# A change to a kernel

A Trainium2 kernel in raw Bass. Each change is traced through the code before it is run; then its result is given, and at the end why.

## The inputs

From the reference program:

~~~python
D_MODEL = 1024
BATCH = 1
SEQ = 256
DEPTH = 2
GRID_W = 64
CTX_LEN = 256
EPS = 1e-6
ROPE_BASE = 10000.0
F32 = jnp.float32
ML_HEADS = 4
ML_QK = 128
ML_V = 256
ML_CHUNK = 64
ML_QKW = ML_HEADS * ML_QK
ML_W = ML_HEADS * ML_V
SSD_HEADS = 16
SSD_P = 64
SSD_N = 64
SSD_GROUPS = 2
SSD_HPG = SSD_HEADS // SSD_GROUPS
SSD_CONV = 5
SSD_CHUNK = 64
SSD_W = SSD_HEADS * SSD_P
SSD_GN = SSD_GROUPS * SSD_N
SSD_XBC = SSD_W + 2 * SSD_GN
MLA_HEADS = 8
MLA_NOPE = 64
MLA_ROPE = 32
MLA_V = 64
MLA_Q_RANK = 384
MLA_KV_RANK = 256
MLA_SCALE = (MLA_NOPE + MLA_ROPE) ** -0.5
Q_BLOCK = 128
RW_HEADS = 16
RW_N = 64
RW_DECAY_RANK = 64
RW_A_RANK = 64
RW_GATE_RANK = 128
RW_W = RW_HEADS * RW_N
N_EXPERTS = 16
N_GROUPS = 4
EXPERTS_PER_GROUP = N_EXPERTS // N_GROUPS
TOP_K = 2
EXPERT_FF = 512
AB_SPLITS = (ML_QKW, ML_QKW, ML_W, ML_W, 2 * ML_HEADS, 2 * ML_HEADS, SSD_W, SSD_XBC, 2 * SSD_HEADS)
AB_IN = sum(AB_SPLITS)
AB_OUT = ML_W + SSD_W
MLA_IN = sum(MLA_SPLITS)
RW_IN = sum(RW_SPLITS)
~~~

The reference program's inputs, by name, type and shape:

~~~text
x: float32 [1, 256, 1024]
c: float32 [1, 1024]
ctx: float32 [1, 256, 1024]
c_ctx: float32 [1024]
w_mod: float32 [2, 1024, 6144]
b_mod: float32 [2, 6144]
norm_g: float32 [2, 4, 1024]
ab_w_in: float32 [1, 1024, 5424]
ab_w_out: float32 [1, 2048, 1024]
ml_i_bias: float32 [1, 2, 4]
ml_f_bias: float32 [1, 2, 4]
ml_norm: float32 [1, 1024]
ssd_conv_w: float32 [1, 5, 1280]
ssd_conv_b: float32 [1, 1280]
ssd_dt_bias: float32 [1, 2, 16]
ssd_a_log: float32 [1, 2, 16]
ssd_d: float32 [1, 16]
ssd_norm: float32 [1, 1024]
cd_w_in: float32 [1, 1024, 4128]
cd_w_out: float32 [1, 1536, 1024]
mla_qn: float32 [1, 384]
mla_w_uq: float32 [1, 384, 768]
mla_kvn: float32 [1, 256]
mla_w_ukv: float32 [1, 256, 1024]
rw_mu: float32 [1, 3456]
rw_w0: float32 [1, 2, 1024]
rw_w2: float32 [1, 2, 64, 1024]
rw_a0: float32 [1, 2, 1024]
rw_a2: float32 [1, 2, 64, 1024]
rw_g2: float32 [1, 128, 1024]
rw_kk: float32 [1, 1024]
rw_ka: float32 [1, 1024]
rw_rk: float32 [1, 16, 64]
rw_ln: float32 [1, 1024]
router_w: float32 [1024, 16]
router_bias: float32 [16]
exp_w_gate: float32 [2, 16, 1024, 512]
exp_w_up: float32 [2, 16, 1024, 512]
exp_w_down: float32 [2, 16, 512, 1024]
sh_w_gate: float32 [2, 1024, 512]
sh_w_up: float32 [2, 1024, 512]
sh_w_down: float32 [2, 512, 1024]
~~~

## The kernel

This version passes the check below. Parts that the changes do not touch are left out, as marked.

~~~python
from contextlib import ExitStack
import numpy as np
import concourse.bass as bass
from concourse import mybir
F32 = mybir.dt.float32
F32R = mybir.dt.float32r
ALU = mybir.AluOpType
ACT = mybir.ActivationFunctionType
AX = mybir.AxisListType
P = 128
D = 1024
KD = D // P
NC_, NL = 256, 256
T = NC_ + NL
# ... lines 15 to 24 left out
L = 64
# ... lines 26 to 28 left out
NSLOT = 3
SLOT = 4096
# ... lines 31 to 34 left out
C_MQ, C_MKV, C_MKR, C_R, C_RK, C_RV, C_LOW = 0, 384, 640, 672, 1696, 2720, 3744
# ... lines 36 to 38 left out
VEC, _n = {}, 0
for _name, _k in VEC_PARTS:
    VEC[_name] = _n
    _n += _k
NVEC = _n
NVT = -(-NVEC // P)
# ... lines 45 to 48 left out
def constants():
# ... lines 50 to 59 left out
    for st, inc in (((s < t), (s <= t)), ((s > t), (s >= t))):
# ... lines 61 to 69 left out
    one = np.ones((P, 2, 8, L), np.float32)
# ... lines 71 to 73 left out
    rows = NL // 64
# ... lines 75 to 83 left out
        self.known, self.new, self.block = known, {}, 0
# ... lines 85 to 90 left out
    def tick(self, *labels):
        self.n += 1
        for label in map(self.steps.name, labels):
            self.steps.new[label] = [self.name, self.n]
        return 1
    def step(self, ins, *labels):
        ins.then_inc(self.sem, self.tick(*labels))
        self.e.wait_ge(self.sem, self.n)
        return ins
    def wait_ge(self, sem, value):
        if sem is not None and self.waited.get(id(sem), 0) < value:
            self.waited[id(sem)] = value
            self.e.wait_ge(sem, value)
def program(nc, A, out, known):
    steps = Steps(known)
    with ExitStack() as ctx:
        def sb(name, shape):
            return ctx.enter_context(nc.sbuf_tensor(name, shape, F32))
        def semaphore(name):
            return ctx.enter_context(nc.semaphore(name))
        pe_done, act_done = semaphore("tensor_steps_done"), semaphore("scalar_steps_done")
        dve_done, pool_done = semaphore("vector_steps_done"), semaphore("gpsimd_steps_done")
        done = {"pe": pe_done, "act": act_done, "dve": dve_done, "pool": pool_done}
        pe, act, dve, pool = (Engine(n, s, steps) for n, s in done.items())
        sp = Engine("sp", None, steps)
        def at(label):
            name, value = steps.known.get(steps.name(label), (None, 0))
            return done.get(name), value
        weights_landed = [semaphore(f"weights_landed_{i}") for i in range(NSLOT)]
        loads_landed, tokens_landed = semaphore("loads_landed"), semaphore("tokens_landed")
# ... lines 121 to 124 left out
        loads = [0]
        def load(eng, dst, src):
            eng.dma_start(dst, src).then_inc(loads_landed, 16)
            loads[0] += 16
        def loads_done(e):
            e.e.wait_ge(loads_landed, loads[0])
        ident, ones, blockones = sb("ident", [P, P]), sb("ones", [P, P]), sb("blockones", [P, P])
        stackid = sb("stackid", [P, 64])
        vec = sb("vec", [P, NVT * P])
# ... lines 134 to 141 left out
        scratch = sb("scratch", [P, T])
# ... lines 143 to 148 left out
        ring = sb("ring", [P, NSLOT, SLOT])
# ... lines 150 to 158 left out
        ps = [banks[:, i, :] for i in range(8)]
        def region(at, *shape, rows=P):
            n = int(np.prod(shape))
            assert at + n <= 35000
            return shaped(arena[0:rows, at:at + n], shape)
# ... lines 164 to 171 left out
        pieces, piece_at = [], {}
        def piece(key, w, r0, kt, c0, n):
            piece_at[key] = len(pieces)
            pieces.append((w[r0:r0 + kt * P, c0:c0 + n].rearrange("(k p) n -> p k n", p=P), kt, n))
# ... lines 176 to 185 left out
        for i, (key, c_) in enumerate(widest):
# ... lines 187 to 192 left out
        def shared(l):
            piece(("sh", l, 0), A["sh_w_gate"][l], 0, 8, 0, 512)
            piece(("sh", l, 1), A["sh_w_up"][l], 0, 8, 0, 512)
            piece(("sh", l, 2), A["sh_w_down"][l], 0, 4, 0, 1024)
        def n_blocks(l):
            tokens = T if l == 0 else NL
            return NE + 2 * tokens // BLOCK - 1
        shared(0)
# ... lines 201 to 210 stand in the diff
        def slot_view(i, kt, n):
            return ring[:, i % NSLOT, 0:kt * n].rearrange("p (k n) -> p k n", k=kt)
        def weights(key):
            i = piece_at[key]
            _, kt, n = pieces[i]
            pe.wait_ge(weights_landed[i % NSLOT], 16 * (i // NSLOT + 1))
            return slot_view(i, kt, n)
        issued = [0]
        def stream_weights(last):
            while issued[0] <= min(last + NSLOT, len(pieces) - 1):
                i = issued[0]
                if i >= NSLOT:
                    sp.wait_ge(*at(("let go", i - NSLOT)))
                src, kt, n = pieces[i]
                nc.sync.dma_start(slot_view(i, kt, n), src).then_inc(weights_landed[i % NSLOT], 16)
                issued[0] += 1
        def let_go(key):
            return ("let go", piece_at[key])
        blocks = [0]
        def block(pe_=None, act_=None, dve_=None, pool_=None, sp_=None, last=None):
            blocks[0] += 1
            steps.block = blocks[0]
            with nc.Block(no_gpsimd_drain=True) as b:
# ... lines 234 to 255 left out
                def _(e):
# ... lines 257 to 261 left out
                    if loads[0]:
                        e.wait_ge(loads_landed, loads[0])
        def bank(tag, j):
            if j >= 8:
                pe.wait_ge(*at((tag, "read", j - 8)))
            return ps[j % 8]
# ... lines 268 to 271 left out
        def mms(o, pairs, first=True, last=True):
            for n, (a, b) in enumerate(pairs):
                m = nc.tensor.matmul(o, a, b, start=first and n == 0, stop=last and n == len(pairs) - 1)
            return m
        def col(name, i):
            return vec[:, VEC[name] + i:VEC[name] + i + 1]
# ... lines 278 to 290 left out
        class Norm:
# ... lines 292 to 298 left out
            def square(self, e, k, src):
                e.wait_ge(*at((self.tag, "summed", k - self.rooms)))
                o = self.sq[:, k % self.rooms, 0:src.shape[-1]]
                if e is act:
                    nc.scalar.activation(o, src, ACT.Square).then_inc(act_done, act.tick((self.tag, "square", k)))
# ... lines 304 to 313 left out
            def take_root(self):
                act.wait_ge(*at((self.tag, "summed", self.n - 1)))
                nc.scalar.activation(self.root, self.sums[:, 0:self.quarter], ACT.Sqrt, bias=epsc[:],
                                     scale=1.0 / self.dim).then_inc(act_done, act.tick((self.tag, "root")))
            def invert(self):
                dve.wait_ge(*at((self.tag, "root")))
# ... lines 320 to 341 left out
        def load_all():
            xin = region(0, TT, D)
            rows = region(4096, NVT, P)
            def sp_():
                nc.sync.dma_start(ident[:], A["ident"]).then_inc(tokens_landed, 16)
                for tt in range(2):
                    nc.sync.dma_start(xin[:, tt, :], A["ctx"][0, tt * P:(tt + 1) * P, :]).then_inc(tokens_landed, 16)
                    nc.sync.dma_start(xin[:, 2 + tt, :], A["x"][0, tt * P:(tt + 1) * P, :]).then_inc(tokens_landed, 16)
                stream_weights(-1)
# ... lines 351 to 369 left out
            def pool_():
                nc.gpsimd.memset(silc[:], 0.0).then_inc(pool_done, pool.tick("silc cleared"))
                nc.gpsimd.memset(ones[:], 1.0).then_inc(pool_done, pool.tick("ones"))
                nc.gpsimd.memset(epsc[:], EPS).then_inc(pool_done, pool.tick("epsc"))
# ... lines 374 to 410 left out
                    nc.vector.tensor_copy(vec[:, t * P:t * P + n], ps[(4, 6, 7)[t]][:, 0:n]).then_inc(dve_done, dve.tick(("load", "read", t)))
# ... lines 412 to 447 left out
        def modulation():
            rows = region(30000, 4, 512)
            def pe_():
                row_sums(0, 0, ps[1])
                norm_u.spread_out()
                for m in range(1, 5):
                    if m < 4:
                        row_sums(0, m, ps[1 + m])
                    turn_row(0, m - 1, rows[:, m - 1], ps[0])
# ... lines 457 to 481 left out
            def sp_():
                stream_weights(piece_at[("x", 2)] - NSLOT)
                nc.sync.dma_start(h_saved, h[:]).then_inc(h_saved_done, 16)
                stream_weights(piece_at[("mod", 0, 3)])
# ... lines 486 to 491 left out
            def pe_(self):
                self.pe_first(len(self.ms))
                self.pe_rest(len(self.ms))
# ... lines 495 to 507 left out
            def act_(self):
                for i in range(len(self.ms)):
                    self.act_piece(i)
# ... lines 511 to 514 left out
            def dve_(self):
                dve.wait_ge(*at(("turned", 1, self.ms[-1])))
                for r0, r1, dst in self.dst:
                    add_bias(1, r0, r1, dst, self.turned)
        def modulated(norm, a, shift, dst, c0=0, sp_=None):
            def pe_():
                norm.spread_out()
            def act_():
                norm.take_root()
                shift_tiles(norm, dst, shift, c0)
            def dve_():
                norm.invert()
                scale_tiles(norm, dst, h, lambda k, s: moda[:, a, k, s:s + 1], c0)
            block(pe_, act_, dve_, None, sp_)
        def residual_modulated(r, v, y, a, shift, dst, c0=0, beside=None, sp_=None):
            def pe_():
                r.spread_out()
                if beside:
                    beside.pe_()
                for k in range(KD):
                    v.sum_quarters(k)
                v.spread_out()
            def act_():
                r.take_root()
                if beside:
                    beside.act_()
                for k in range(KD):
                    act.wait_ge(*at(("h", k)))
                    v.square(act, k, h[:, k, c0:T])
                v.take_root()
                shift_tiles(v, dst, shift, c0)
# ... lines 546 to 558 left out
            def pool_():
                nc.gpsimd.memset(m_rw, 0.0).then_inc(pool_done, pool.tick("router cleared"))
# ... lines 561 to 589 left out
        def parts_of(j):
            key, _ = split_jobs[j]
            high, low = rooms_of_parts[key[0] == "z"][j % 2]
# ... lines 593 to 604 left out
        def split_low(j, *also):
            high, low = parts_of(j)
# ... lines 607 to 615 left out
        def project_gates():
            def pe_():
# ... lines 618 to 622 left out
                for j in range(N_GATE_JOBS):
                    o = bank("pg", 1 + j)
                    high, low = parts_of(j)
# ... lines 626 to 634 left out
                    else:
                        pe.wait_ge(*at(("w low", j)))
                        pairs = []
# ... lines 638 to 641 left out
            def act_():
                split_high(0)
                split_high(1)
                act.wait_ge(h_saved_done, 16)
                for k in range(KD):
                    nc.scalar.activation(u_high[:, k, :], a_u_plain[:, k, :], ACT.Copy).then_inc(act_done, act.tick(("u high", k)))
                for j in range(2, N_GATE_JOBS + 2):
                    split_high(j)
# ... lines 650 to 662 left out
            def pool_():
                nc.gpsimd.memset(a_xbc[:, :, :, 0:2], 0.0).then_inc(pool_done, pool.tick())
                nc.gpsimd.memset(a_xbc[:, :, :, 258:260], 0.0).then_inc(pool_done, pool.tick())
                nc.gpsimd.memset(a_zero_row, 0.0).then_inc(pool_done, pool.tick("zero row"))
                nc.gpsimd.memset(a_v[:, :, :, MLV:MLV + 1], 1.0).then_inc(pool_done, pool.tick())
                for j in range(N_GATE_JOBS + 2):
                    split_low(j, *([("pg", 0)] if j == 1 else []))
            def sp_():
# ... lines 671 to 717 left out
        def project_rest():
# ... lines 719 to 722 left out
            raw, dt, la, dt_rows = a_gates[:, 2, :], tmp32[4], tmp32[5], tmp32[6]
# ... lines 724 to 783 left out
            jobs = [(key, f) for key in ("q", "k", ("v", 0), ("v", 1), ("o", 0), ("o", 1), ("z", 0), ("z", 1)) for f in range(4)]
            def pe_():
                for j, (key, f) in enumerate(jobs):
                    J = N_GATE_JOBS + j
                    high, low = parts_of(J)
                    pe.wait_ge(*at(("w low", J)))
                    if key[0] == "v":
                        for tt in range(TT):
# ... lines 792 to 794 left out
                            c, pairs = slice(tt * P, tt * P + P), []
# ... lines 796 to 860 left out
            def pool_():
                for j in range(N_GATE_JOBS + 2, len(split_jobs)):
                    split_low(j)
# ... lines 864 to 995 left out
            def sp_():
                sp.wait_ge(h_saved_done, 16)
                load(nc.sync, h[:], h_saved)
# ... lines 999 to 1016 left out
            def act_():
                nc.scalar.activation(head_sums, head_sums, ACT.Sqrt, bias=epsc[:], scale=1.0 / MLV).then_inc(act_done, act.tick("head roots"))
                act.wait_ge(*at("head inverses"))
                for j in range(1, 16, 2):
                    x, inv = head_tile(j)
                    nc.scalar.activation(x, x, ACT.Copy, scale=inv).then_inc(act_done, act.tick(("normed", j)))
                beside.act_()
# ... lines 1024 to 1064 left out
            def act_():
                for j in range(0, 16, 2):
                    read(act, lambda o, i: nc.scalar.activation(o, i, ACT.Copy), j)
            def dve_():
                for j in range(1, 16, 2):
                    read(dve, nc.vector.tensor_copy, j)
# ... lines 1071 to 1103 left out
            def act_():
                for it in range(n):
                    hd, d, _, _ = head(it)
                    if it >= 3:
                        act.wait_ge(*at(("y", it - 3)))
                    act.wait_ge(*at(("masked", it)))
                    exponentials(it, d, weights_of[it % 3], ps[it % 4], masked[:, it % 2],
                                 lambda s: c_b[:, d, s, d * SSH + hd:d * SSH + hd + 1])
# ... lines 1112 to 1146 left out
            def pe_():
                beside.pe_first(2)
                for k in range(8):
                    norm.sum_quarters(k)
                norm.spread_out()
                beside.pe_rest(2)
# ... lines 1153 to 1182 left out
        def out_projection(l, mix, kt, c0, y, w_at, norm_y):
# ... lines 1184 to 1189 left out
            def pe_():
                for t in range(16):
                    j, q = divmod(t, 4)
                    pe.wait_ge(*at(("w low", t)))
                    for f in range(2):
                        c = slice(f * P, (f + 1) * P)
                        pairs = []
# ... lines 1197 to 1229 left out
            def pool_():
                for t in range(16):
                    pool.wait_ge(*at(("w high", t)))
                    nc.gpsimd.tensor_tensor(w_low[:, t % 2], landed(t), whole(w_high[:, t % 2]), ALU.subtract).then_inc(pool_done, pool.tick(("w low", t), *((let_go(("out", l, t // 4)),) if t % 4 == 3 else ())))
            def dve_():
                for k in range(8, kt):
                    dve.wait_ge(*at(("mix high", k)))
                    vsub(mix_low[:, k, :], mix[:, k, :], whole(mix_high[:, k, :])).then_inc(dve_done, dve.tick(("mix low", k)))
                for j in range(8):
                    dve.wait_ge(*at(("op", j)))
                    nc.vector.tensor_copy(y[:, j, c0:T], ps[j][:, 0:T - c0]).then_inc(dve_done, dve.tick(("op", "read", j)))
# ... lines 1241 to 1253 left out
            def act_():
                for j in range(0, 8, 2):
                    act.wait_ge(*at(("op", j)))
                    nc.scalar.activation(y[:, j, c0:T], ps[j][:, 0:n], ACT.Copy).then_inc(act_done, act.tick(("op", "read", j)))
                    act.wait_ge(*at(("op", "read", j)))
                    norm_y.square(act, j, y[:, j, c0:T])
            def dve_():
                for j in range(1, 8, 2):
                    dve.wait_ge(*at(("op", j)))
                    dve.step(nc.vector.tensor_copy(y[:, j, c0:T], ps[j][:, 0:n]), ("op", "read", j))
                    norm_y.square(dve, j, y[:, j, c0:T])
# ... lines 1265 to 1286 left out
        def moe_block(l, c0, next_norm=None):
# ... lines 1288 to 1319 left out
            def sp_():
# ... lines 1321 to 1596 left out
            def route_slots():
# ... lines 1598 to 1602 left out
                J = n // BLOCK - 1
# ... lines 1604 to 1631 left out
            def dve_():
                one = nc.vector.scalar_tensor_tensor
# ... lines 1634 to 1671 left out
                for t in range(nt):
                    dve.wait_ge(*at(("y root", t)))
                    dve.step(nc.vector.reciprocal(roots[:, t:t + 1], roots[:, t:t + 1]))
                    dve.step(nc.vector.tensor_scalar(m_ysh[:, t, :], m_ysh[:, t, :], roots[:, t:t + 1], None, ALU.mult), ("y scaled", t))
                for s, c, ci in segments(c0):
                    dve.wait_ge(*at(("y turned", ci.stop // P - 1)))
                    for k in range(KD):
                        y = ps[4 * (ci.start // 256) + k // 2][:, 256 * (k % 2):256 * (k % 2) + 256]
                        one(h[:, k, c], y, moda[:, 3, k, s:s + 1], h[:, k, c], ALU.mult, ALU.add).then_inc(dve_done, dve.tick("h", ("h", s, k)))
# ... lines 1681 to 1683 left out
            def finish_rows():
                one, o = nc.vector.scalar_tensor_tensor, m_yg
                for half in range(2):
                    dve.wait_ge(*at(("gain", half)))
                for t in range(nt):
                    dve.wait_ge(*at(("y", t)))
                    vmul(o[:, t, 0, :], m_ysh[:, t, :], m_gain).then_inc(dve_done, dve.tick(("y gained", t)))
                    dve.wait_ge(*at(("y root", t)))
                    dve.step(nc.vector.reciprocal(roots[:, t:t + 1], roots[:, t:t + 1]), ("y gained", t))
                    for half in range(2):
                        c = slice(512 * half, 512 * half + 512)
                        one(o[:, t, 0, c], o[:, t, 0, c], roots[:, t:t + 1], m_htok[:, t, c], ALU.mult, ALU.add).then_inc(
                            dve_done, dve.tick(("out", t, half)))
            def pool_():
# ... lines 1698 to 1712 left out
            block(pe_, act_, dve_, pool_, sp_)
        def router_tables():
            sp.wait_ge(*at("router cleared"))
            load(nc.sync, m_rw[:, :, 0:NE], A["router_w"].rearrange("(k p) e -> p k e", p=P))
            load(nc.sync, m_bias, A["router_bias"].rearrange("(o e) -> o e", o=1).to_broadcast([P, NE]))
            load(nc.sync, m_before, A["before"])
# ... lines 1719 to 1728 stand in the diff
        b_u = region(28416, KD, T)
        n_q, n_kv = region(5376, 3, NL), region(6144, 2, T)
        n_kr = region(7168, 2, T)
        n_uq, n_ukv = region(8192, 3, AH, HD + ROPE), region(11264, 2, D)
# ... lines 1733 to 1741 left out
        def project_mla():
            i_kv = piece_at["mkv"]
            def pe_():
                w = weights("mq")
                for f in range(3):
                    mms(ps[f][:, 0:NL], [(w[:, k, f * P:(f + 1) * P], b_u[:, k, lat]) for k in range(KD)]).then_inc(pe_done, pe.tick(("q", f), *((let_go("mq"),) if f == 2 else ())))
                w = weights("mkv")
                for f in range(2):
                    mms(ps[3 + f], [(w[:, k, f * P:(f + 1) * P], b_u[:, k, :]) for k in range(KD)]).then_inc(pe_done, pe.tick(("kv", f)))
# ... lines 1751 to 1754 left out
                m.then_inc(pe_done, pe.tick("kr", let_go("mkv")))
                for k in range(3):
                    norm_q.sum_quarters(k)
                for k in range(2):
                    norm_kv.sum_quarters(k)
            def pool_():
                _, kt, n = pieces[i_kv]
                pool.wait_ge(weights_landed[i_kv % NSLOT], 16 * (i_kv // NSLOT + 1))
                swap(n_krs, slot_view(i_kv, kt, n)[:, :, 256:288], pool, "kr swapped")
                pool.wait_ge(loads_landed, loads[0] + 16 * 8)
                for k in range(3):
                    swap(n_uq[:, k, :, HD:HD + ROPE], n_uq[:, k, :, NOPE:HD], pool, "uq swapped")
            def act_():
                for f in range(3):
                    act.wait_ge(*at(("q", f)))
                    nc.scalar.activation(n_q[:, f, :], ps[f][:, 0:NL], ACT.Copy).then_inc(act_done, act.tick(("q copied", f)))
# ... lines 1771 to 1774 left out
                    norm_kv.square(act, f, n_kv[:, f, :])
            def dve_():
                for f in range(2):
                    dve.wait_ge(*at(("kv", f)))
                    nc.vector.tensor_copy(n_kv[:, f, :], ps[3 + f]).then_inc(dve_done, dve.tick(("kv copied", f)))
                dve.wait_ge(*at("kr"))
                dve.wait_ge(loads_landed, loads[0] + 16 * 8)
                r, r2 = slice(64, 96), slice(96, 128)
                nc.vector.tensor_copy(n_kr[r, 0, 0:NC_], ps[5][r, 0:NC_]).then_inc(dve_done, dve.tick())
                vmul(n_kr[r, 0, lat], ps[5][r, lat], b_rope[r, 0, :]).then_inc(dve_done, dve.tick())
                dve.step(vmul(n_kr[r, 1, lat], ps[5][r2, lat], b_rope[r2, 1, :]))
                vadd(n_kr[r, 0, lat], n_kr[r, 0, lat], n_kr[r, 1, lat]).then_inc(dve_done, dve.tick())
            def sp_():
                load(nc.sync, b_rope[64:96], A["rope"])
                load(nc.sync, b_rope[96:128], A["rope"])
                for k in range(3):
# ... lines 1791 to 1797 stand in the diff
            def pe_():
                norm_q.spread_out()
                norm_kv.spread_out()
            def act_():
                norm_q.take_root()
                norm_kv.take_root()
            def dve_():
                norm_q.invert()
                norm_kv.invert()
                for norm, x, n, gain in ((norm_q, n_q, 3, "mla_qn"), (norm_kv, n_kv, 2, "mla_kvn")):
                    norm.spread_landed(dve)
                    for k in range(n):
                        nc.vector.scalar_tensor_tensor(x[:, k, :], x[:, k, :], col(gain, k), norm.inv, ALU.mult,
                                                       ALU.mult).then_inc(dve_done, dve.tick())
            block(pe_, act_, dve_)
        def attention_heads():
# ... lines 1814 to 1816 left out
            def pe_():
                for pair in range(AH // 2):
                    for hd in (2 * pair, 2 * pair + 1):
                        if hd >= 4:
                            pe.wait_ge(*at(("q read", hd - 4)))
                        mms(ps[hd % 4][:, 0:NL], [(n_uq[:, k, hd, :], n_q[:, k, :]) for k in range(3)]).then_inc(pe_done, pe.tick(("q", hd)))
# ... lines 1823 to 1829 left out
                for tt in range(TT):
                    pe.wait_ge(*at(("v read", tt - 2)))
                    mms(ps[6 + tt % 2], [(n_kv[:, k, tt * P:(tt + 1) * P], ukv[:, k, :, 64:128]) for k in range(2)]).then_inc(pe_done, pe.tick(("v", tt)))
            def dve_():
                one = nc.vector.scalar_tensor_tensor
                for hd in range(AH):
# ... lines 1836 to 1838 left out
                    one(t, o[r, 0:NL], ASCALE, b_rope[r, 0, :], ALU.mult, ALU.mult).then_inc(dve_done, dve.tick())
                    dve.step(one(n_qh[r, hd, :], o[r2, 0:NL], ASCALE, b_rope[r2, 1, :], ALU.mult, ALU.mult), ("q read", hd))
                    vadd(n_qh[r, hd, :], n_qh[r, hd, :], t).then_inc(dve_done, dve.tick())
            def act_():
                for hd in range(AH):
                    act.wait_ge(*at(("k", hd // 2)))
                    rows = slice(64 * (hd % 2), 64 * (hd % 2) + 64)
                    nc.scalar.activation(n_kh[0:64, hd, :], ps[4 + hd // 2 % 2][rows, :], ACT.Copy).then_inc(act_done, act.tick(("k read", hd)))
# ... lines 1847 to 1849 left out
            def pool_():
                for hd in range(AH):
                    nc.gpsimd.tensor_copy(n_kh[r, hd, :], n_kr[r, 0, :]).then_inc(pool_done, pool.tick())
            block(pe_, act_, dve_, pool_)
        def attention():
# ... lines 1855 to 1858 left out
            def pe_():
                def scores(j):
                    hd, jt = job(j)
                    pe.wait_ge(*at(("P", j - 2)))
                    mms(ps[j % 2], [(n_qh[0:HD, hd, jt * P:(jt + 1) * P], n_kh[0:HD, hd, :])]).then_inc(pe_done, pe.tick(("scores", j)))
# ... lines 1864 to 1920 left out
            block(pe_, act_, dve_)
        def project_rwkv():
            raw = region(32512, 2, 2, 258)
            tmp = region(33544, T)
# ... lines 1925 to 1943 stand in the diff
                return slot_view(i, *pieces[i][1:])[:, :, f * P:(f + 1) * P]
# ... lines 1945 to 1954 stand in the diff
                    act.wait_ge(weights_landed[i % NSLOT], 16 * (i // NSLOT + 1))
                    act.wait_ge(*at(("rw", j - 2)))
                    nc.scalar.activation(w_high[:, j % 2], landed(j), ACT.Copy).then_inc(act_done, act.tick(("w high", j)))
# ... lines 1958 to 1961 left out
                for j, (_, _, dst, _) in enumerate(jobs):
                    if j + 2 < len(jobs):
                        split_high(j + 2)
# ... lines 1965 to 1979 stand in the diff
                    s = slice(1, 2) if dst.shape[-1] == NL else slice(0, 2)
                    x, n = raw[:, j % 2, s], s.stop - s.start
                    t, o = (y.rearrange("p (s t) -> p s t", s=n) for y in (tmp[:, 0:256 * n], dst))
                    one = nc.vector.scalar_tensor_tensor
# ... lines 1984 to 1997 stand in the diff
                                     start=True, stop=True)
            return m
        def make_pick(pick):
# ... lines 2001 to 2043 stand in the diff
                flat = arena[:, 24064 + a:24064 + a + 8 * L] if d == 0 else ringflat[:, a:a + 8 * L]
                return flat.rearrange("p (h t) -> p h t", t=L)
            s = {n_: at(i) for i, n_ in enumerate(
                ("a0", "a1", "r0", "r1", "vt", "Ot", "RB", "RK", "D", "Dt", "D2", "D2t", "T", "S", "A", "t", "Pinv", "AK", "bt", "kt"))}
            s.update(b=s["A"], k=s["t"])
            s.update(D4=s["D"], D4t=s["Dt"], D8t=s["D2t"], N=s["D"], V1=s["D2"], V2=s["D2t"], V3=s["Dt"], U=s["D2t"])
            s["W"] = (scratch[:] if d == 0 else arena[:, 0:512]).rearrange("p (h t) -> p h t", t=L)
# ... lines 2051 to 2062 left out
        st = [staging(0), staging(1)]
        natural = ("a", "b", "k", "r", "S", "Y1", "Y", "z", "za")
        banks_taken, bank_user = [0], [{}, {}]
        def rwkv_round(n, main, front):
# ... lines 2067 to 2090 left out
            def pe_round():
# ... lines 2092 to 2106 left out
                def head(n_, pairs, d, p, hf):
                    for q, (a, b) in enumerate(pairs):
                        rows = half(d, hf, a)
# ... lines 2110 to 2118 left out
                def both_wide(n_, a, b, left, right):
                    for p in range(8):
                        for d, hf in four:
                            rows = half(d, hf, a)
# ... lines 2123 to 2125 left out
                def each_wide(n_, a, b, left, right, d):
                    for p in range(8):
                        for hf in range(2):
                            rows = half(d, hf, a)
# ... lines 2130 to 2137 left out
                def turned(n_, x):
                    for p in range(8):
                        for d, hf in four:
                            rows = slice(64 * hf, 64 * hf + 64)
                            m = nc.tensor.matmul(view(d, n_)[half(d, hf, n_), p, :], x[d][rows, p, :], ident[rows, rows], start=True, stop=True)
                    m.then_inc(pe_done, pe.tick((n, n_ + " product", 0), (n, n_ + " product", 1)))
                def low_rank(n_, w, x):
                    for p in range(8):
                        for d, hf in ((0, 0), (1, 1), (0, 1), (1, 0)):
                            rows, c = slice(64 * d, 64 * d + 64), first_column(next_seg, j, d)
# ... lines 2148 to 2329 left out
            def dve_round():
# ... lines 2331 to 2416 left out
                if main:
                    for d in range(2):
                        s = now[d]
                        end = s["end"].unsqueeze(2).to_broadcast([P, 8, L])
                        dve.wait_ge(*at_(("S product", d)))
# ... lines 2422 to 2446 left out
        def rwkv_chunks():
            chunks = [(seg, j) for seg in range(2) for j in range(NC_ // L)]
            rounds = [rwkv_round(n, chunks[n - 1] if n else None, chunks[n] if n < len(chunks) else None) for n in range(len(chunks) + 1)]
            def pe_():
                for one in rounds:
                    one[0]()
            def act_():
                for one in rounds:
                    one[1]()
            def dve_():
                for one in rounds:
                    one[2]()
# ... lines 2459 to 2465 stand in the diff
            asum, bonus, sq = (region(24064 + 2048 * i, KD, NL) for i in range(3))
            root, pick = region(30208, NL, rows=16), region(30464, 30)
            def pe_():
                pe.wait_ge(*at("pick"))
                for f in range(KD):
                    pe.wait_ge(*at(("y square", f)))
                    nc.tensor.matmul(ps[7][0:16, 0:NL], pick[:, 14 - 2 * f:30 - 2 * f], sq[:, f, :], start=f == 0,
                                     stop=f == KD - 1).then_inc(pe_done, pe.tick("y sums"))
                for f in range(KD):
                    for d in range(2):
                        j, r = 2 * f + d, slice(64 * d, 64 * d + 64)
                        pe.wait_ge(*at(("rate", j - 6)))
                        mms(ps[j % 6][:, 0:NL], [(b_a2[r, f * P:(f + 1) * P], b_al[r, lat])]).then_inc(pe_done, pe.tick(("rates", j)))
                pe.wait_ge(*at("y inv"))
                for f in range(KD):
                    pe.wait_ge(*at(("rk sum operand", f)))
# ... lines 2482 to 2485 left out
                    spread_heads(o[:, NL:T], f, root).then_inc(pe_done, pe.tick(("ro", f)))
                    pe.wait_ge(*at(("gated", f - 3)))
                    mms(ps[3 + f % 3][:, 0:NL], [(b_g2[:, f * P:(f + 1) * P], b_gl)]).then_inc(pe_done, pe.tick(("gate", f)))
            def act_():
                for f in range(KD):
                    nc.scalar.activation(sq[:, f, :], b_y[:, f, :], ACT.Square).then_inc(act_done, act.tick(("y square", f)))
                act.wait_ge(*at("y sums"))
                nc.scalar.activation(root, ps[7][0:16, 0:NL], ACT.Sqrt, bias=epsc[0:16, :], scale=1.0 / RN).then_inc(act_done, act.tick("y root"))
                for f in range(KD):
                    for d in range(2):
                        j = 2 * f + d
                        act.wait_ge(*at(("rates", j)))
                        nc.scalar.activation((asum, bonus)[d][:, f, :], ps[j % 6][:, 0:NL], ACT.Sigmoid,
                                                      bias=col("rw_a0", 8 * d + f)).then_inc(act_done, act.tick(("rate", j)))
            def dve_():
                one = nc.vector.scalar_tensor_tensor
                dve.step(nc.vector.tensor_scalar(ka2, ka1, 2.0, None, ALU.mult))
                dve.wait_ge(*at("y root"))
                dve.step(nc.vector.reciprocal(root, root), "y inv")
                for f in range(KD):
# ... lines 2506 to 2508 left out
                    dve.step(nc.vector.tensor_scalar(a, a, col("rw_ka", f), ka2[:, f:f + 1], ALU.mult, ALU.add))
                    dve.step(vmul(a, a, b_k[:, f, lat]))
                    dve.step(one(a, a, col("rw_rk", f), b_r[:, f, :], ALU.mult, ALU.mult), ("rk sum operand", f))
                for f in range(KD):
                    dve.wait_ge(*at(("ro", f)))
                    dve.step(vmul(bonus[:, f, :], b_v[:, f, lat], ps[f % 3][:, 0:NL]))
                    dve.step(one(b_y[:, f, :], b_y[:, f, :], col("rw_ln", f), ps[f % 3][:, NL:T], ALU.mult, ALU.mult), ("normed", f))
                    dve.step(vadd(b_y[:, f, :], b_y[:, f, :], bonus[:, f, :]))
                    dve.wait_ge(*at(("gate", f)))
# ... lines 2518 to 2524 stand in the diff
        project_gates()
        project_rest()
        mlstm()
# ... lines 2528 to 2534 left out
        residual_modulated(norm_y, Norm("v", KD, T, D, 14520, 5, 6), a_y, 1, 24, m_v, 0,
                           Beside([9, 10, 11], 1, [(36, 48, mod[:, 36:48])]), router_tables)
        norm_u1 = Norm("u", 2 * KD, T, D, 0, 0, 4)
        moe_block(0, 0, norm_u1)
        modulated(norm_u1, 0, 0, b_u)
        project_mla()
        norm_latents()
# ... lines 2542 to 2548 stand in the diff
        norm_y1 = Norm("y", KD, NL, D, 0, 0, 4)
        out_projection_whole(1, b_mix, 12, NC_, b_out, norm_y1)
        residual_modulated(norm_y1, Norm("v", KD, NL, D, 12288, 5, 6), b_out, 1, 24, m_v, NC_, None, router_tables)
# ... lines 2552 to 2572 left out
~~~

## The check

Each version is built for the chip and then run in the instruction-level simulator with its race detector on. The run must end, and the outputs must be finite and agree with the reference within bounds. A version can fail by a data race, a semaphore race, a deadlock, NaN or inf, wrong values, a read of memory that it has not written, or a refusal by the build. The simulator fills memory that was never written with NaN and refuses most reads of bytes that still belong to an earlier tile.

## Change 1, to the kernel above

~~~diff
--- before.py
+++ after.py
@@ -201,10 +201,12 @@
         w_in1 = A["cd_w_in"][0]
         piece("mq", w_in1, 0, 8, C_MQ, 384)
         piece("mkv", w_in1, 0, 8, C_MKV, 288)
-        for n_, c_ in (("r", C_R), ("rk", C_RK), ("rv", C_RV)):
+        for j in range(2):
+            piece(("rk", j), w_in1, 0, 8, C_RK + j * 512, 512)
+        piece("low", w_in1, 0, 8, C_LOW, 384)
+        for n_, c_ in (("r", C_R), ("rv", C_RV)):
             for j in range(2):
                 piece((n_, j), w_in1, 0, 8, c_ + j * 512, 512)
-        piece("low", w_in1, 0, 8, C_LOW, 384)
         for j in range(4):
             piece(("out", 1, j), A["cd_w_out"][0], 0, 12, j * 256, 256)
         shared(1)
@@ -1719,10 +1721,11 @@
             load(nc.sync, m_rc, A["routing"])
         b_rope = region(0, 2, NL)
         b_rmask = region(512, 2, 6, L)
-        b_restart = region(1280, 2, 8 * L)
-        b_w2, b_a2, b_g2 = region(2304, D), region(3328, D), region(4352, D)
+        b_kk = region(1280, KD, T)
+        ringflat = ring[:].rearrange("p s n -> p (s n)")
+        b_w2, b_a2 = ringflat[:, 10240:10240 + D], ringflat[:, 11264:11264 + D]
+        b_restart, b_g2 = region(15616, 2, 8 * L), region(16640, D)
         b_r, b_k, b_v = region(5376, KD, NL), region(7424, KD, T), region(11520, KD, T)
-        b_kk = region(15616, KD, T)
         b_mix = region(19712, 12, NL)
         b_att, b_y = b_mix[:, 0:4, :], b_mix[:, 4:12, :]
         b_tw, b_al, b_gl = region(22784, T), region(23296, T), region(23808, NL)
@@ -1791,7 +1794,6 @@
                     load(nc.sync, n_uq[:, k, :, 0:HD], A["mla_w_uq"][0][k * P:(k + 1) * P, :].rearrange("p (h x) -> p h x", h=AH))
                 load(nc.sync, n_ukv, A["mla_w_ukv"][0].rearrange("(k p) n -> p k n", p=P))
                 load(nc.sync, b_rmask, A["rmask"])
-                load(nc.sync, b_restart, A["restart"])
             block(pe_, act_, dve_, pool_, sp_, last="mkv")
         norm_q, norm_kv = Norm("nq", 3, NL, QR, 13312, 7, 1), Norm("nkv", 2, T, KVR, 15488, 0, 2)
         def norm_latents():
@@ -1925,19 +1927,48 @@
             u_high, u_low = parts_region(15616 - PARTS, KD, T), parts_region(28416 - PARTS, KD, T)
             w_high = parts_region(24064 - PARTS, 2, KD, P)
             w_low = parts_region(26112 - PARTS, 2, KD, P)
-            jobs = [(("r", j // 4), j % 4, b_r[:, j, :], j) for j in range(8)]
-            jobs += [(("rk", j // 4), j % 4, b_k[:, j, :], 8 + j) for j in range(8)]
+            jobs = [(("rk", j // 4), j % 4, b_k[:, j, :], 8 + j) for j in range(8)]
+            jobs += [("low", 0, b_tw, 24), ("low", 1, b_al, 25), ("low", 2, b_gl, 26)]
+            jobs += [(("r", j // 4), j % 4, b_r[:, j, :], j) for j in range(8)]
             jobs += [(("rv", j // 4), j % 4, b_v[:, j, :], 16 + j) for j in range(8)]
-            jobs += [("low", 0, b_tw, 24), ("low", 1, b_al, 25), ("low", 2, b_gl, 26)]
+            last_job = len(jobs) - 1
+            sq, root, pick = region(20736, 4, T), scratch[:], region(28160, 34)
+            def sum_keys(k0):
+                for k in range(k0, k0 + 4):
+                    pe.wait_ge(*at(("ksq", k)))
+                for k in range(k0, k0 + 4):
+                    q, c = 32 * (k % 4), 2 - 2 * (k // 4)
+                    m = nc.tensor.matmul(ps[7][q:q + 32, :], pick[:, c:c + 32], sq[:, k % 4, :], start=k < 4, stop=k >= 4)
+                m.then_inc(pe_done, pe.tick(*[("ksum", k) for k in range(k0, k0 + 4)]))
+            def spread_keys(k0):
+                pe.wait_ge(*at("kinv"))
+                for hf in range(2):
+                    for k in range(k0, k0 + 4):
+                        q = 32 * (k % 4)
+                        pe.wait_ge(*at(("kn", k - 4)))
+                        r = q + 2 * (k // 4) + hf
+                        m = nc.tensor.matmul(ps[3 + k % 4][64 * hf:64 * hf + 64, :], ident[q:q + 32, r:r + 1].to_broadcast([32, 64]),
+                                             root[q:q + 32, :], start=True, stop=True, tile_position=(q, 64 * hf))
+                m.then_inc(pe_done, pe.tick(*[("kspread", k) for k in range(k0, k0 + 4)]))
             def pe_():
                 pe.wait_ge(*at(("u low", KD - 1)))
                 for j, (_, _, dst, _) in enumerate(jobs):
                     c0 = T - dst.shape[-1]
                     pe.wait_ge(*at(("w low", j)))
+                    pe.wait_ge(*at(("rw", "read", j - 3)))
                     pairs = []
                     for k in range(KD):
                         pairs += three(w_high[:, j % 2, k, :], w_low[:, j % 2, k, :], u_high[:, k, c0:T], u_low[:, k, c0:T])
-                    mms(bank("rw", j)[:, c0:T], pairs).then_inc(pe_done, pe.tick(("rw", j)))
+                    mms(ps[j % 3][:, c0:T], pairs).then_inc(pe_done, pe.tick(("rw", j)))
+                    if j == 6:
+                        pe.wait_ge(*at("pick"))
+                        sum_keys(0)
+                    if j == 10:
+                        sum_keys(4)
+                    if j == 14:
+                        spread_keys(0)
+                    if j == 19:
+                        spread_keys(4)
             def landed(j):
                 key, f, _, _ = jobs[j]
                 i = piece_at[key]
@@ -1945,10 +1976,18 @@
             def pool_():
                 nc.gpsimd.memset(raw[:, :, :, 0:1], 0.0).then_inc(pool_done, pool.tick("pads"))
                 nc.gpsimd.memset(raw[:, :, :, 257:258], 0.0).then_inc(pool_done, pool.tick("pads"))
+                nc.gpsimd.memset(pick, 0.0).then_inc(pool_done, pool.tick("pick cleared"))
+                pool.wait_ge(*at("pick cleared"))
+                nc.gpsimd.tensor_copy(pick[:, 2:4], blockones[:, 0:P:64]).then_inc(pool_done, pool.tick("pick"))
                 for j, (key, f, _, _) in enumerate(jobs):
                     pool.wait_ge(*at(("w high", j)))
                     last = f == (2 if key == "low" else 3)
                     nc.gpsimd.tensor_tensor(w_low[:, j % 2], landed(j), whole(w_high[:, j % 2]), ALU.subtract).then_inc(pool_done, pool.tick(("w low", j), *((let_go(key),) if last else ())))
+                pool.wait_ge(*at(("ksum", KD - 1)))
+                nc.gpsimd.memset(b_y, 0.0).then_inc(pool_done, pool.tick())
+                nc.gpsimd.memset(st[1]["S"], 0.0).then_inc(pool_done, pool.tick())
+                pool.wait_ge(*at(("rw", last_job)))
+                nc.gpsimd.memset(st[0]["S"], 0.0).then_inc(pool_done, pool.tick())
             def act_():
                 def split_high(j):
                     i = piece_at[jobs[j][0]]
@@ -1965,15 +2004,25 @@
                     act.wait_ge(*at(("rw", j)))
                     act.wait_ge(*at(("mixed", j - 2)))
                     s = slice(1, 2) if dst.shape[-1] == NL else slice(0, 2)
-                    nc.scalar.activation(raw[:, j % 2, s, 1:257], ps[j % 8].rearrange("p (s t) -> p s t", s=2)[:, s],
+                    nc.scalar.activation(raw[:, j % 2, s, 1:257], ps[j % 3].rearrange("p (s t) -> p s t", s=2)[:, s],
                                                   ACT.Copy).then_inc(act_done, act.tick(("rw", "read", j)))
-                act.wait_ge(*at(("mixed", 26)))
-                nc.scalar.activation(b_tw, b_tw, ACT.Tanh).then_inc(act_done, act.tick())
-                nc.scalar.activation(b_gl, b_gl, ACT.Sigmoid).then_inc(act_done, act.tick())
+                    k = j - 2
+                    if 0 <= k < KD:
+                        act.wait_ge(*at(("ksum", k - 4)))
+                        nc.scalar.activation(sq[:, k % 4, :], b_k[:, k, :], ACT.Square, scale=col("rw_kk", k)).then_inc(act_done, act.tick(("ksq", k)))
+                    if j == 11:
+                        act.wait_ge(*at(("ksum", KD - 1)))
+                        nc.scalar.activation(root, ps[7], ACT.Sqrt).then_inc(act_done, act.tick("kroot"))
+                    if j == 13:
+                        nc.scalar.activation(b_tw, b_tw, ACT.Tanh).then_inc(act_done, act.tick())
+                        nc.scalar.activation(b_gl, b_gl, ACT.Sigmoid).then_inc(act_done, act.tick())
             def dve_():
                 for k in range(KD):
                     dve.wait_ge(*at(("u high", k)))
                     vsub(u_low[:, k, :], b_u[:, k, :], whole(u_high[:, k, :])).then_inc(dve_done, dve.tick(("u low", k)))
+                for i, x in enumerate(("rw_w0", "rw_a0")):
+                    nc.vector.tensor_scalar(half_bias[:, i], vec[:, VEC[x]:VEC[x] + 16], 0.5, None, ALU.mult).then_inc(dve_done, dve.tick())
+                nc.vector.tensor_scalar(ka1, vec[:, VEC["rw_ka"]:VEC["rw_ka"] + 8], -1.0, 1.0, ALU.mult, ALU.add).then_inc(dve_done, dve.tick())
                 dve.wait_ge(*at("pads"))
                 for j, (_, _, dst, m) in enumerate(jobs):
                     dve.wait_ge(*at(("rw", "read", j)))
@@ -1984,14 +2033,22 @@
                     dve.step(vadd(t, x[:, :, 0:256], x[:, :, 2:258]))
                     dve.step(one(t, t, 0.5, x[:, :, 1:257], ALU.mult, ALU.subtract))
                     dve.step(one(o, t, col("rw_mu", m), x[:, :, 1:257], ALU.mult, ALU.add), ("mixed", j))
+                    if j == 12:
+                        dve.wait_ge(*at("kroot"))
+                        dve.step(nc.vector.tensor_scalar(root, root, 1e-12, None, ALU.max))
+                        dve.step(nc.vector.reciprocal(root, root), "kinv")
+                    k = j - 15
+                    if 0 <= k < KD:
+                        dve.wait_ge(*at(("kspread", k)))
+                        one(b_kk[:, k, :], b_k[:, k, :], col("rw_kk", k), ps[3 + k % 4], ALU.mult, ALU.mult).then_inc(dve_done, dve.tick(("kn", k)))
             def sp_():
+                stream_weights(piece_at[("rv", 1)] - NSLOT)
+                sp.wait_ge(*at(let_go(("rv", 0))))
                 load(nc.sync, b_w2, A["rw_w2"].rearrange("l a r n -> (l a r) n"))
                 load(nc.sync, b_a2, A["rw_a2"].rearrange("l a r n -> (l a r) n"))
-                load(nc.sync, b_g2, A["rw_g2"].rearrange("l r n -> (l r) n"))
-            def sp_all():
-                sp_()
-                stream_weights(piece_at["low"] - NSLOT)
-            block(pe_, act_, dve_, pool_, sp_all)
+                sp.wait_ge(*at(("rw", last_job)))
+                load(nc.sync, b_restart, A["restart"])
+            block(pe_, act_, dve_, pool_, sp_)
         def spread_heads(o, k, rows):
             for hf in range(2):
                 m = nc.tensor.matmul(o[64 * hf:64 * hf + 64, :], ident[0:16, 2 * k + hf:2 * k + hf + 1].to_broadcast([16, 64]), rows,
@@ -2001,43 +2058,6 @@
             nc.gpsimd.memset(pick, 0.0).then_inc(pool_done, pool.tick("pick cleared"))
             pool.wait_ge(*at("pick cleared"))
             nc.gpsimd.tensor_copy(pick[:, 14:16], blockones[:, 0:P:64]).then_inc(pool_done, pool.tick("pick"))
-        def key_norms():
-            sq, root, pick = region(24064, 2, T), region(25088, T, rows=16), region(25600, 30)
-            def act_():
-                for k in range(KD):
-                    act.wait_ge(*at(("ksum", k - 2)))
-                    nc.scalar.activation(sq[:, k % 2, :], b_k[:, k, :], ACT.Square, scale=col("rw_kk", k)).then_inc(act_done, act.tick(("ksq", k)))
-                act.wait_ge(*at(("ksum", KD - 1)))
-                nc.scalar.activation(root, ps[0][0:16, :], ACT.Sqrt).then_inc(act_done, act.tick("kroot"))
-            def pe_():
-                pe.wait_ge(*at("pick"))
-                for k in range(KD):
-                    pe.wait_ge(*at(("ksq", k)))
-                    nc.tensor.matmul(ps[0][0:16, :], pick[:, 14 - 2 * k:30 - 2 * k], sq[:, k % 2, :], start=k == 0,
-                                     stop=k == KD - 1).then_inc(pe_done, pe.tick(("ksum", k)))
-                pe.wait_ge(*at("kinv"))
-                for k in range(KD):
-                    if k >= 4:
-                        pe.wait_ge(*at(("kn", k - 4)))
-                    spread_heads(ps[1 + k % 4], k, root).then_inc(pe_done, pe.tick(("kspread", k)))
-            def dve_():
-                dve.wait_ge(*at("kroot"))
-                dve.step(nc.vector.tensor_scalar(root, root, 1e-12, None, ALU.max))
-                dve.step(nc.vector.reciprocal(root, root), "kinv")
-                for k in range(KD):
-                    dve.wait_ge(*at(("kspread", k)))
-                    nc.vector.scalar_tensor_tensor(b_kk[:, k, :], b_k[:, k, :], col("rw_kk", k), ps[1 + k % 4],
-                                                   ALU.mult, ALU.mult).then_inc(dve_done, dve.tick(("kn", k)))
-                for i, x in enumerate(("rw_w0", "rw_a0")):
-                    nc.vector.tensor_scalar(half_bias[:, i], vec[:, VEC[x]:VEC[x] + 16], 0.5, None, ALU.mult).then_inc(dve_done, dve.tick())
-                nc.vector.tensor_scalar(ka1, vec[:, VEC["rw_ka"]:VEC["rw_ka"] + 8], -1.0, 1.0, ALU.mult, ALU.add).then_inc(dve_done, dve.tick())
-            def pool_():
-                make_pick(pick)
-                nc.gpsimd.memset(b_y, 0.0).then_inc(pool_done, pool.tick())
-                for d in range(2):
-                    nc.gpsimd.memset(st[d]["S"], 0.0).then_inc(pool_done, pool.tick())
-            block(pe_, act_, dve_, pool_)
-        ringflat = ring[:].rearrange("p s n -> p (s n)")
         def staging(d):
             def at(i):
                 a = 512 * i
@@ -2459,7 +2479,9 @@
             def pool_():
                 for one in rounds[:-1]:
                     one[3]()
-            block(pe_, act_, dve_, pool_)
+            def sp_():
+                load(nc.sync, b_g2, A["rw_g2"].rearrange("l r n -> (l r) n"))
+            block(pe_, act_, dve_, pool_, sp_)
         ka1 = region(34584, 8)
         half_bias = region(34600, 2, 16)
         def rwkv_out():
@@ -2518,7 +2540,7 @@
                     vmul(b_y[:, f, :], b_y[:, f, :], ps[3 + f % 3][:, 0:NL]).then_inc(dve_done, dve.tick(("gated", f)))
             def pool_():
                 make_pick(pick)
-            block(pe_, act_, dve_, pool_, lambda: stream_weights(piece_at["low"]))
+            block(pe_, act_, dve_, pool_, lambda: stream_weights(piece_at[("rv", 1)]))
         ka2 = region(34592, 8)
         load_all()
         modulation()
@@ -2542,7 +2564,6 @@
         attention_heads()
         attention()
         project_rwkv()
-        key_norms()
         rwkv_chunks()
         rwkv_out()
         b_out = region(24064, KD, T)
~~~

### Trace

1. The hunks in order.
 - Pieces: the ring order becomes mq, mkv, rk0, rk1, low, r0, r1, rv0, rv1. The count is unchanged.
 - Regions: `b_kk` moves to arena 1280..5376. `b_w2` and `b_a2` move to ringflat 10240..12288. `b_restart` goes to 15616..16640 and `b_g2` to 16640..17664.
 - `project_mla.sp_`: the load of `b_restart` is removed, which touches semaphore `loads_landed`.
 - `project_rwkv`: new job order; key sums and spreads on banks 3..7; `sq`, `root`, `pick`; projections on banks 0..2; loads of w2, a2 and restart.
 - `key_norms` is removed as a block, and `ringflat` is defined earlier.
 - `rwkv_chunks` gains an sp that loads g2. `rwkv_out` streams up to rv1.

2. Ring order. With mq at index m, rk0 is m+2, low is m+4, rv0 is m+7 and rv1 is m+8. `block(..., last="mkv")` precedes the rk pieces, and `project_rwkv` streams to `piece_at[("rv", 1)]`, the last piece before "out". `issued` reaches rv1 by waiting on "let go" of r0, which pool ticks at f == 3. The low piece is let go at f == 2. The order of jobs follows the order of pieces: rk 0..7, low 8..10, r 11..18, rv 19..26. This is consistent.

3. Regions. `b_rmask` takes 512 + 2·6·64 = 1280, so `b_kk` starts at its end, and 1280 + 8·512 = 5376, where `b_r` begins. `b_restart` and `b_g2` lie on `u_high` (15616..19712). The restart load waits for `("rw", last_job)`, the last matmul that reads `u_high`, and the g2 load comes in the next block. No overlap remains among these.

4. Ring tail. Staging for d = 1 has 20 names of 512, so it ends at 10240, exactly where `b_w2` begins. The loads there wait for `let_go(("rv", 0))`. Is rv0 in slot 2 (8192..12288)? That needs m % 3 == 1, and the piece lines before mq are left out, so it cannot be settled here.

5. Removed load in `project_mla`. The waits that count a fixed number of loads in that block are `pool.wait_ge(loads_landed, loads[0] + 16 * 8)` and, in `dve_`, `dve.wait_ge(loads_landed, loads[0] + 16 * 8)`. Neither line is in a hunk, so both keep the constant 8. How many loads does `sp_` issue now?
 - `b_rope[64:96]` and `b_rope[96:128]`: 2.
 - `n_uq` for k in 0, 1, 2: 3.
 - `n_ukv`: 1.
 - `b_rmask`: 1.
 The total is 7, or 7·16 = 112. Before, `b_restart` made it 8, or 128, which matches the constant exactly.

6. Could `loads[0]` be evaluated after `sp_` has run, so that the meaning of the constant differs? Then the former version would have waited for base + 256 when only base + 128 was ever posted by this block. With base read before `sp_`, the former version waits for base + 128 and gets it, which agrees with the passing code. So the wait is base + 128 and the block now supplies base + 112.

7. Could a later load supply the missing 16? After the rmask load, `sp_` of this block ends. `norm_latents`, `attention_heads` and `attention` pass no sp function with loads (`block(pe_, act_, dve_)` or with `pool_`). The next `load` is in `project_rwkv.sp_`, after `sp.wait_ge(*at(let_go(("rv", 0))))`. That tick comes from pool's `("w low", j)` in `project_rwkv`, far behind the pool wait in `project_mla` in pool's own instruction stream. So sp would wait for pool, and pool waits for a load that sp has not issued. The circle holds even if blocks had no barrier between them. Each earlier load adds 16 to the base as well, so no surplus exists: a DMA raises its semaphore by 16 in all, as the Trainium skill states in its DMA page.

8. DVE is held the same way. It passes `at("kr")` and then stops at the count, so the "kr" rotation never runs and the block never ends. No engine is left that can add to `loads_landed`.

9. The remaining places, briefly. `sq` at 20736..22784 is the same storage as `b_y`; pool's `memset(b_y, 0.0)` waits for `("ksum", KD - 1)`, ticked by the last matmul that reads `sq`. `pick` at 28160..28194 sits after `w_low` (26112 + 2048 = 28160) and before `u_low` at 28416, taking the printed shapes as 4-byte elements.

10. Banks. Projections use `ps[j % 3]` and wait for `("rw", "read", j - 3)`. Sums use bank 7, spreads use banks 3..6, and the second round waits for `("kn", k - 4)`. For the spread at j == 14, "kinv" comes from DVE after mixing job 12, which needs "rw" 12, already issued by PE; ACT's "kroot" follows `("ksum", 7)` at j == 10. At j == 10 PE needs `("ksq", 7)`, which ACT ticks after reading job 9, and "mixed" 7 has been awaited there. `("kn", 0..3)` come at DVE jobs 15..18, before PE reaches its spread after j == 19. No cycle appears in this order.

11. Sums. Four matmuls of one column quadrant each go to partitions q..q+32 of bank 7, with `start=k < 4` and `stop=k >= 4`. The quadrants are separate zero regions by the skill's PSUM page, so the start of one quadrant does not clear another. Rows 2..31 of each quadrant carry zeros or further head sums: for k < 4, c = 2 puts the pick columns at rows 0..1; for k >= 4, c = 0 puts them at rows 2..3. The spread picks row q + 2·(k // 4) + hf, which agrees. `root` is clamped at 1e-12 before the reciprocal, so zero rows stay finite.

12. The S memset for d = 0 at 24064 + 6656 = 30720 lies on `u_low`; it waits for `("rw", last_job)`. For the d = 1 memset in the ring, every `w high` has been awaited by then; `("w high", 26)` follows `("rw", 24)`, and so pool's own `w_low` through job 24.

13. Weighing. Slot placement in step 4 stays open but is reached only in `project_rwkv`. The missing load in `project_mla` is met earlier and on every schedule: pool and DVE wait for base + 128 while only base + 112 can ever arrive. The forecast is a hang in `project_mla`, on `loads_landed`.

Verdict before the run: it deadlocks (chance of passing: 3 in 100).

### Result

The version deadlocked.

~~~text
DeadlockException: Deadlock detected!
simulate(): machine quiescent with 15 timeline(s) still parked — deadlock:
  Core 0: PL waits for SP, SP waits for PL.
  Core 0: PL is stuck at I-11787 (TensorCopy, kernel.py:1743): loads_landed (Sem107) is 656 and must be >= 672. SP I-13599 (DMACopy, kernel.py
~~~

## Trying a fix

Step 5 found it: `project_mla` now posts seven loads, and `loads_landed` stops at 656, one load of 16 short of the 672 that PL needs. `pool_` and `dve_` both still count eight. Both need seven; reloading `b_restart` would undo its move.

~~~diff
--- before.py
+++ after.py
@@ -1765,5 +1765,5 @@
                 pool.wait_ge(weights_landed[i_kv % NSLOT], 16 * (i_kv // NSLOT + 1))
                 swap(n_krs, slot_view(i_kv, kt, n)[:, :, 256:288], pool, "kr swapped")
-                pool.wait_ge(loads_landed, loads[0] + 16 * 8)
+                pool.wait_ge(loads_landed, loads[0] + 16 * 7)
                 for k in range(3):
                     swap(n_uq[:, k, :, HD:HD + ROPE], n_uq[:, k, :, NOPE:HD], pool, "uq swapped")
@@ -1782,5 +1782,5 @@
                     nc.vector.tensor_copy(n_kv[:, f, :], ps[3 + f]).then_inc(dve_done, dve.tick(("kv copied", f)))
                 dve.wait_ge(*at("kr"))
-                dve.wait_ge(loads_landed, loads[0] + 16 * 8)
+                dve.wait_ge(loads_landed, loads[0] + 16 * 7)
                 r, r2 = slice(64, 96), slice(96, 128)
                 nc.vector.tensor_copy(n_kr[r, 0, 0:NC_], ps[5][r, 0:NC_]).then_inc(dve_done, dve.tick())
~~~

Both waits then ask for 656, the full count of the seven loads, so they still cover `b_rope` and `n_uq` completely. No storage moves. The risk is what the hang hid: the slot of `rv0` under `b_w2` and `b_a2`, and the new sums and spreads in `project_rwkv`. A slot 2 for `rv0` fits the layout, since a following "out" piece of 3072 elements ends at 11264, where `b_a2` begins. A pass is likely. Chance of passing: 87 in 100.

The patched version passed the check.

The run confirms seven loads in `project_mla`, and that the hang hid no second fault which the check finds. It does not show which slot `rv0` has; the forecast inferred that from the layout, since the piece lines that would settle it are left out, and the patched version was not run on a chip. The patch cures the fault, adds no order and gives up nothing of the change. Both hunks ran together, so neither is proven alone. No other printed wait on `loads_landed` adds a fixed number of loads.

## Why change 1 failed

The rule comes from the code: a wait on a running total must not exceed what is posted before it or can still be posted without it. The Trainium skill, in its DMA page, gives each DMA a total of 16. Before the change the eighth load, of `b_restart`, made the constant true. A chip would hang as well, since no further increment could arrive.

The trace in hindsight. Steps 5 to 7 decided it, and they hold: seven loads against a constant of eight, and no later `load` reachable.

Step 1, "`rwkv_out` streams up to rv1", is false: `stream_weights(last)` runs to `last + NSLOT`, so it reaches three pieces past rv1.

Step 10, "come at DVE jobs 15..18, before PE reaches its spread after j == 19", is false as an order. Job 19 needs the read of job 16, which needs only "mixed" 14. The line `pe.wait_ge(*at(("kn", k - 4)))` does the ordering.

Step 4 rested on left-out pieces. The pass of the patched version shows only that the simulator found no clash there, not which slot rv0 has.

To carry over. When a load is added to a block, removed from it or moved, recount the loads that still raise its semaphore and compare with every hard-coded total that the block's other engines wait for.
